# A change to a kernel

A Trainium2 kernel in Tile. Each change is traced through the code before it is run; then its result is given, and at the end why.

## The inputs

From the reference program:

~~~python
D_MODEL = 1024
BATCH = 1
SEQ = 256
DEPTH = 2
CHUNK = 64
Q_BLOCK = 128
ROPE_THETA = 10000.0
EPS = 1e-6
A_HEADS = 4
A_HEAD_DIM = 64
A_WIDTH = A_HEADS * 2 * A_HEAD_DIM
B_HEADS = 8
B_HEAD_DIM = 64
B_WIDTH = B_HEADS * B_HEAD_DIM
IDX_HEADS = 4
IDX_DIM = 64
TOPK_MAX = 256
C_HEADS = 8
C_HEAD_DIM = 64
C_WIDTH = C_HEADS * C_HEAD_DIM
C_LEFT_CHUNKS = 8
REL_CLIP = 256
N_EXPERTS = 16
N_GROUPS = 4
EXPERTS_PER_GROUP = N_EXPERTS // N_GROUPS
TOP_K = 2
D_FF_EXPERT = 512
N_BRANCHES = 3
IN_SIZES = (
    A_WIDTH, A_WIDTH, A_WIDTH,
    B_WIDTH, B_HEAD_DIM, B_HEAD_DIM,
    IDX_HEADS * IDX_DIM, IDX_DIM, IDX_HEADS,
    C_WIDTH, C_WIDTH, C_WIDTH,
    N_BRANCHES * D_MODEL,
)
IN_COLS = sum(IN_SIZES)
kernel_name = "hybrid_gated_diff_dsa_chunkband_grouped_moe"
~~~

The reference program's inputs, by name, type and shape:

~~~text
x: float32 [1, 256, 1024]
c: float32 [1, 1024]
positions: int32 [1, 256]
norm1_g: float32 [2, 1024]
norm2_g: float32 [2, 1024]
w_mod: float32 [2, 1024, 6144]
b_mod: float32 [2, 6144]
w_in: float32 [2, 1024, 7108]
lambda_q1: float32 [2, 64]
lambda_k1: float32 [2, 64]
lambda_q2: float32 [2, 64]
lambda_k2: float32 [2, 64]
a_norm_g: float32 [2, 128]
c_rel_bias: float32 [2, 8, 513]
w_branch_a: float32 [2, 512, 1024]
w_branch_b: float32 [2, 512, 1024]
w_branch_c: float32 [2, 512, 1024]
w_out: float32 [2, 1024, 1024]
router_w: float32 [1024, 16]
router_b: float32 [16]
exp_w1: float32 [2, 16, 1024, 512]
exp_w3: float32 [2, 16, 1024, 512]
exp_w2: float32 [2, 16, 512, 1024]
final_g: float32 [1024]
~~~

## The kernel

This version passes the check below. Parts that the changes do not touch are left out, as marked.

~~~python
import math
from contextlib import ExitStack
import numpy as np
import concourse.bass as bass
import concourse.tile as tile
from concourse import mybir
from concourse.masks import make_identity
F32 = mybir.dt.float32
F32R = mybir.dt.float32r
BF16 = mybir.dt.bfloat16
I32 = mybir.dt.int32
AF = mybir.ActivationFunctionType
ALU = mybir.AluOpType
AX = mybir.AxisListType
PSUM = bass.MemoryType.PSUM
SP = mybir.EngineType.SP
L = 2
D = 1024
T = 256
KT = D // 128
NE = 16
FF = 512
EPS = 1e-6
NEG = -1.0e30
PICKED = -3.0e30
TWO_PI = 2.0 * math.pi
PI_A, PI_B, PI_C = 6.28125, 1.9350051879882812e-3, 3.01991598195675e-7
ROUND = 12582912.0
PI_SAFE = 3.1415925
COLS = {
# ... lines 31 to 34 left out
}
def _pack(parts):
    at, o = {}, 0
    for n, w in parts:
        at[n] = (o, o + w)
        o += w
    return at, o
SM, SM_W = _pack((("bmod", 96), ("n1", 16), ("n2", 16), ("fg", 8), ("rb", 16), ("ag", 2), ("rw", 128)))
EARLY, EARLY_W = _pack((("c", 8), ("inv", 32), ("lq", 256), ("lk", 256)))
N_DENSE = 3
HEAVY = list(range(3, 8))
HEAVY_W = [-(-(2 * T // (i + 1)) // 8) * 8 for i in HEAVY]
HEAVY_OFF = [sum(HEAVY_W[:j]) for j in range(len(HEAVY))]
HEAVY_GROUPS = [[0, 1], [2, 3, 4]]
LIGHT_OFF = sum(HEAVY_W)
LIGHT0 = 8
SLOTS = LIGHT_OFF + 64 * (NE - LIGHT0)
SEQ = ["D0", "L0", "H0", "H1", "L1", "D1", "H2", "L2", "H3", "D2", "H4", "L3"]
ORDER = ["gB0", "bi", "bq", "aq", "ak", "av", "cq", "ck", "cv", "gB1", "gA0", "gA1"]
RAW_BUFS = 6
RAW_EXTRA = 1
HALF_BUFS = 4
NEAR = 6
MOD_PLAN = [{3: (0, 4), 5: (0, 5), 7: (0, 6), 9: (0, 7), 11: (0, 8), 13: (0, 9), 15: (1, 0), 17: (1, 1)},
            {3: (1, 6), 5: (1, 7), 7: (1, 8), 9: (1, 9)}]
ROUTE_MODS = [[(1, 2), (1, 3), (0, 10), (0, 11)], [(1, 10), (1, 11)]]
EDGE_MODS = [4, 5]
FILL_A = 2
def expert_steps():
    steps, prev, rest = [], None, []
    for name in SEQ:
        outs = rest
        if prev is not None:
            outs = outs + [("out", prev, x) for x in range(3 if prev[0] == "D" else 5)]
        for x in range(4):
            steps.append(("in", name, x))
            n = 2 if x == 0 and rest else 1
            steps += outs[:n]
            outs = outs[n:]
        prev, rest = name, outs
    return steps + rest + [("out", prev, x) for x in range(3 if prev[0] == "D" else 5)]
class Unit:
    __slots__ = ("src", "n", "key", "tile", "slot", "halves", "block")
    def __init__(self, key, src, n=512, block=None):
        self.key, self.src, self.n, self.block = key, src, n, block
        self.tile, self.slot, self.halves = None, None, None
class Kernel:
    def __init__(self, ctx, tc, a):
        self.ctx, self.tc, self.a = ctx, tc, a
        self.nc = tc.nc
        self.g = ctx.enter_context(tc.tile_pool(name="g", bufs=1))
        self.ring = ctx.enter_context(tc.tile_pool(name="ring", bufs=1))
        self.ps = ctx.enter_context(tc.tile_pool(name="ps", bufs=1, space=PSUM))
        self.stream, self.issued = [], 0
        self.slots = [f"raw{i}" for i in range(RAW_BUFS)]
        self.e = None
        self.preps = []
        self.prep_at = 0
        self.ready = set()
        self.n_names = 0
    def nm(self, s):
        self.n_names += 1
        return f"{s}{self.n_names}"
    def psum(self, tag):
        return self.ps.tile([128, 512], F32, tag=tag, name=self.nm(tag), bufs={"mm": 3, "t": 2, "y": 3}[tag])
    def t(self, pool, shape, dt, tag, bufs=1):
        return pool.tile(shape, dt, tag=tag, name=self.nm(tag), bufs=bufs)
    def add(self, key, src, n=512, block=None, split=True):
        u = Unit(key, src, n, block)
        self.stream.append(u)
        if split:
            self.preps.append(u)
    def pump(self):
        while self.issued < len(self.stream):
            u = self.stream[self.issued]
            if u.block is not None and u.block not in self.ready:
                return
            fits = [x for x in self.slots if x[0] == "r" or u.block is not None]
            if not fits:
                return
            u.slot = fits[0]
            self.slots.remove(u.slot)
            u.tile = self.t(self.ring if u.slot[0] == "r" else self.e, [128, 4, 512], F32, u.slot)
            self.nc.sync.dma_start(u.tile[:, :, :u.n], u.src())
            self.issued += 1
    def raw(self, key):
        for u in self.stream:
            if u.key == key:
                assert u.tile is not None, key
                return u
        raise KeyError(key)
    def release(self, u):
        if u.slot[0] == "r" or self.e is not None:
            self.slots.append(u.slot)
        self.pump()
    def prep_one(self):
# ... lines 131 to 140 left out
        hi = self.t(self.ring, [128, 2, 512], F32R, "hi", HALF_BUFS)
        lo = self.t(self.ring, [128, 2, 512], F32R, "lo", HALF_BUFS)
# ... lines 143 to 148 left out
        return True
    def split_to(self, u, h, ahead=2):
        want = 2 * self.preps.index(u) + h
        ahead = min(ahead, 2 * len(self.preps) - 1 - want)
        while self.prep_at <= want:
            assert self.prep_one(), u.key
        near = self.stream.index(u) + NEAR
        while self.prep_at <= want + ahead and self.stream.index(self.preps[self.prep_at // 2]) <= near:
            if not self.prep_one():
                break
        return u.halves[h]
    def prologue(self):
        nc, g, a = self.nc, self.g, self.a
        t = self.t
        tmp = self.tc.tile_pool(name="pro", bufs=1)
# ... lines 164 to 168 left out
        S = {k: self.sm[:, o:e] for k, (o, e) in SM.items()}
# ... lines 170 to 173 left out
        self.xT = t(g, [128, KT, T], F32, "xT")
# ... lines 175 to 178 left out
        self.ones = t(g, [128, 128], F32, "ones")
# ... lines 180 to 200 left out
        cs = t(pro, [128, 8], F32, "cs")
# ... lines 202 to 241 left out
        tmp.__exit__(None, None, None)
        self.mod = [t(g, [128, 6, 8], F32, f"mod{l}") for l in range(L)]
        self.scale = [[t(g, [128, 8], F32, f"sc{l}{j}") for j in range(2)] for l in range(L)]
    def mod_matmul(self, l, c):
        nc = self.nc
        acc = self.psum("mm")
        for h in range(2):
            u = self.raw(("mod", l, c, h))
            for q in range(4):
                nc.tensor.matmul(acc[32 * q:32 * q + 32], self.cact[:, 4 * h + q, :], u.tile[:, q, :],
                                 start=(h == 0), stop=(h == 1), tile_position=(0, 32 * q), skip_group_check=True)
            self.release(u)
        sb = self.t(self.g, [128, 512], F32, "modsb", 2)
        nc.scalar.copy(sb, acc)
        return sb
    def mod_finish(self, l, c, sb):
        nc = self.nc
        tp = self.psum("t")
        for b in range(4):
            nc.tensor.transpose(tp[:, 128 * b:128 * b + 128], sb[:, 128 * b:128 * b + 128], self.ident)
        j, k0 = divmod(4 * c, 8)
        out = self.mod[l][:, j, k0:k0 + 4]
        nc.vector.tensor_reduce(out, tp.rearrange("p (b q r) -> p b q r", b=4, q=4)[:, :, :, 0], axis=AX.X, op=ALU.add)
        o = SM["bmod"][0] + 48 * l + 4 * c
        nc.vector.tensor_add(out, out, self.sm[:, o:o + 4])
        if j in (1, 4):
            o = SM["n1" if j == 1 else "n2"][0] + 8 * l + k0
            nc.vector.scalar_tensor_tensor(self.scale[l][j // 4][:, k0:k0 + 4], out, 1.0, self.sm[:, o:o + 4],
                                           op0=ALU.add, op1=ALU.mult)
    def mod_chunk(self, l, c):
        self.mod_finish(l, c, self.mod_matmul(l, c))
    def table(self, func):
        self.nc.scalar.activation(self.junk, self.eps, func)
    def sum_squares(self, acc, k, router=False):
        nc = self.nc
        for tt in range(2 if router else 0):
            nc.tensor.matmul(acc[:, 17 * tt:17 * tt + 16], self.xT[:, k, 128 * tt:128 * tt + 128], self.srw[:, k],
                             start=(k == 0 and tt == 0), stop=(k == KT - 1), skip_group_check=True)
        sq = self.t(self.g, [128, T], F32, "uv", 2)
        nc.scalar.activation(sq, self.xT[:, k], AF.Square)
        for tt in range(2):
            nc.tensor.matmul(acc[:, 17 * tt + 16:17 * tt + 17], sq[:, 128 * tt:128 * tt + 128], self.ones[:, 0:1],
                             start=(k == 0 and tt == 0 and not router), stop=(k == KT - 1), skip_group_check=True)
    def rstd(self, acc):
        nc = self.nc
        r = self.t(self.g, [128, 2], F32, "rst")
        nc.scalar.activation(r, acc[:, :34].rearrange("p (a e) -> p a e", a=2)[:, :, 16], AF.Sqrt, bias=self.eps,
                             scale=1.0 / D)
        nc.vector.reciprocal(r, r)
        return r
    def spread(self, r):
        nc = self.nc
        std = self.t(self.g, [128, T], F32, "std")
        for tt in range(2):
            nc.vector.tensor_scalar(std[:, 128 * tt:128 * tt + 128], self.ident, r[:, tt:tt + 1], None, op0=ALU.mult)
        ps = self.psum("t")
        nc.tensor.matmul(ps[:, :T], self.ones, std, start=True, stop=True)
        return ps[:, :T]
    def router_terms(self, l):
        nc = self.nc
        rw = self.S["rw"].rearrange("p (k e) -> p k e", k=KT)
        self.srw = self.t(self.g, [128, KT, 16], F32, "srw")
        nc.vector.tensor_tensor(self.srw, rw, self.scale[l][1].unsqueeze(2).to_broadcast([128, KT, 16]), op=ALU.mult)
        srs = self.t(self.g, [128, T], F32, "uv", 2)[:, :128]
        nc.vector.tensor_tensor(srs.rearrange("p (k e) -> p k e", k=KT), rw, self.mod[l][:, 3].unsqueeze(2).to_broadcast([128, KT, 16]), op=ALU.mult)
        tp = self.psum("t")
        nc.tensor.matmul(tp[:, :128], self.ones, srs, start=True, stop=True)
        self.cst = self.t(self.g, [128, 16], F32, "cst")
        nc.vector.tensor_reduce(self.cst, tp[:, :128].rearrange("p (k e) -> p e k", k=KT), axis=AX.X, op=ALU.add)
    def modulate(self, rstd, scale, shift):
        nc = self.nc
        self.uh = self.t(self.g, [128, KT, T], F32R, "uh")
        self.ul = self.t(self.g, [128, KT, T], F32R, "ul")
        low = None
        for k in range(KT):
            v = self.t(self.g, [128, T], F32, "uv", 2)
            nc.vector.scalar_tensor_tensor(v, self.xT[:, k], scale[:, k:k + 1], rstd, op0=ALU.mult, op1=ALU.mult)
            sh = shift[:, k:k + 1]
            nc.scalar.activation(self.uh[:, k], v, AF.Identity, bias=sh)
            if low is not None:
                self.low_part(*low)
            low = (k, v, sh)
            if k == KT - 1:
                self.low_part(*low)
            if k % 2:
                yield
    def u_parts(self):
        return [[x[:, k] for k in range(KT)] for x in (self.uh, self.ul)]
    def low_part(self, k, v, sh):
        self.nc.vector.scalar_tensor_tensor(self.ul[:, k], v, sh, self.uh[:, k].bitcast(F32), op0=ALU.add,
                                            op1=ALU.subtract)
    def by_token(self, key, outs):
        nc = self.nc
        for h in range(2):
            u = self.raw((*key, h))
            for q in range(2):
                hi, lo = self.split_to(u, q)
                for tt in range(2):
                    o = outs[tt][:, :u.n]
                    for k in range(2):
                        kk = 4 * h + 2 * q + k
                        uh = self.uh[:, kk, 128 * tt:128 * tt + 128]
                        ul = self.ul[:, kk, 128 * tt:128 * tt + 128]
                        nc.tensor.matmul(o, uh, hi[:, k, :u.n], start=(kk == 0), stop=False)
                        nc.tensor.matmul(o, uh, lo[:, k, :u.n], start=False, stop=False)
                        nc.tensor.matmul(o, ul, hi[:, k, :u.n], start=False, stop=(kk == 7))
            yield
    def by_channel(self, key, outs, mh, ml):
        nc = self.nc
        for h in range(2):
            u = self.raw((*key, h))
            for q in range(2):
                hi, lo = self.split_to(u, q)
                for b in range(4):
                    o = outs[b // 2][:, T * (b % 2):T * (b % 2) + T]
                    cs = slice(128 * b, 128 * b + 128)
                    for k in range(2):
                        kk = 4 * h + 2 * q + k
                        nc.tensor.matmul(o, hi[:, k, cs], mh[kk], start=(kk == 0 and b % 2 == 0), stop=False,
                                         skip_group_check=True)
                        nc.tensor.matmul(o, hi[:, k, cs], ml[kk], start=False, stop=False, skip_group_check=True)
                        nc.tensor.matmul(o, lo[:, k, cs], mh[kk], start=False, stop=(kk == 7),
                                         skip_group_check=True)
            yield
    def rope(self, ps, tt, n):
        nc = self.nc
        nh = n // 64
        r = self.t(self.w, [128, 512], F32, "rope", 2)
        s = self.t(self.w, [128, 512], F32, "rope_s", 1)
        v = ps[:, :n].rearrange("p (h e) -> p h e", e=64)
        rv = r[:, :n].rearrange("p (h e) -> p h e", e=64)
        sv = s[:, :n].rearrange("p (h e) -> p h e", e=64)
        nc.vector.tensor_mul(rv, v, self.cos[:, tt].unsqueeze(1).to_broadcast([128, nh, 64]))
        nc.vector.tensor_mul(sv[:, :, 0:32], v[:, :, 32:64],
                             self.sin[:, tt, 0:32].unsqueeze(1).to_broadcast([128, nh, 32]))
        nc.vector.tensor_mul(sv[:, :, 32:64], v[:, :, 0:32],
                             self.sin[:, tt, 32:64].unsqueeze(1).to_broadcast([128, nh, 32]))
        return r, s
    def to_channels(self, r, dst, tt):
        nc = self.nc
        tp = self.psum("t")
        for b in range(4):
            nc.tensor.transpose(tp[:, 128 * b:128 * b + 128], r[:, 128 * b:128 * b + 128], self.ident)
        nc.scalar.copy(dst[:, :, 128 * tt:128 * tt + 128], tp.rearrange("p (b q) -> p b q", b=4))
    def post_rope(self, outs):
        rs = []
        for tt in range(2):
            r, s = self.rope(outs[tt], tt, 512)
            self.nc.vector.tensor_add(r, r, s)
            rs.append(r)
        return rs
    def post_bi(self, outs):
        nc = self.nc
        self.vB = self.t(self.w, [128, 2, 64], F32, "vB")
# ... lines 396 to 417 left out
    def hide(self, v, qt):
        nk = 256 if qt else 128
        self.nc.vector.memset(v[0:64, :, nk - 64:nk], NEG)
    def pick(self, qt):
        nc = self.nc
        nk = 256 if qt else 128
        s = self.scores(qt, self.qkB, (1, 2), self.qkB, lambda b: 3)
        rel = self.t(self.w, [128, 2, 512], F32, "p", 2)
        for r in range(2):
            nc.scalar.activation(rel[:, r, :2 * nk], s[r][:, :2 * nk], AF.Relu)
        sc = self.t(self.w, [128, T], F32, f"sc{qt}")
        for h in range(4):
            v = rel[:, h % 2, nk * (h // 2):nk * (h // 2) + nk]
            w = self.iw[:, qt, h:h + 1]
            if h == 0:
                nc.vector.tensor_scalar(sc[:, :nk], v, w, None, op0=ALU.mult)
            else:
                nc.vector.scalar_tensor_tensor(sc[:, :nk], v, w, sc[:, :nk], op0=ALU.mult, op1=ALU.add)
        self.hide(sc[:, :nk].unsqueeze(1), qt)
        self.sc[qt] = sc
    def top(self, qt, rounds):
        nc = self.nc
        nk = 256 if qt else 128
        sc = self.sc[qt][:, :nk]
        for _ in range(rounds):
            m8 = self.t(self.w, [128, 8], F32, "m8", 2)
            nc.vector.max(m8, sc)
            nc.vector.match_replace(sc, m8, sc, PICKED)
    def top_mask(self, qt):
        nk = 256 if qt else 128
        sc = self.sc[qt][:, :nk]
        self.nc.vector.tensor_scalar(sc, sc, 0.5 * (NEG + PICKED), NEG, op0=ALU.is_gt, op1=ALU.mult)
# ... lines 450 to 532 left out
        nc.scalar.activation(rs, self.ssA, AF.Sqrt, bias=self.eps, scale=1.0 / 128.0)
# ... lines 534 to 538 left out
    def turn_a(self):
# ... lines 540 to 542 left out
        for qt in range(2):
# ... lines 544 to 549 left out
            nc.vector.scalar_tensor_tensor(yl[:, :, qs], tv, g, yh[:, :, qs].bitcast(F32), op0=ALU.mult,
                                           op1=ALU.subtract)
    def branch(self, br, c, first, last):
        nc = self.nc
        u = self.raw(("br", self.l, br, c))
        yh, yl = self.y[br]
        halves = [self.split_to(u, 0, 3), self.split_to(u, 1)]
        for d in range(2):
            o = self.psum("mm")
            for e in range(2):
                oo = o[:, T * e:T * e + T]
                cs = slice(128 * (2 * d + e), 128 * (2 * d + e) + 128)
                for b in range(4):
                    hi, lo = halves[b // 2]
                    nc.tensor.matmul(oo, hi[:, b % 2, cs], yh[:, b], start=(b == 0), stop=False)
                    nc.tensor.matmul(oo, hi[:, b % 2, cs], yl[:, b], start=False, stop=False)
                    nc.tensor.matmul(oo, lo[:, b % 2, cs], yh[:, b], start=False, stop=(b == 3))
            ks = slice(4 * c + 2 * d, 4 * c + 2 * d + 2)
            gate = self.sg[br][:, ks]
            nc.vector.tensor_mul(gate, gate, o.rearrange("p (e t) -> p e t", e=2))
            if not first:
                m = self.sg[self.acc][:, ks]
                nc.vector.tensor_add(m, m, gate)
                if last:
                    nc.scalar.copy(self.mh[c][:, 2 * d:2 * d + 2], m)
                    nc.vector.tensor_sub(self.ml[c][:, 2 * d:2 * d + 2], m, self.mh[c][:, 2 * d:2 * d + 2].bitcast(F32))
    def mixers(self, l):
        nc, a = self.nc, self.a
        self.l = l
        w = self.w
        self.sc, self.y, self.sg = {}, {}, {}
        t = self.t
        after = {}
        def at(step, fn):
            after.setdefault(step, []).append(fn)
        order = ORDER
        step_of = {c: 2 * i for i, c in enumerate(order)}
        held = {}
        self.ssA = t(w, [128, 2, 4], F32, "ssA")
        def post(c):
            outs = held[c]
            if c == "bi":
                held["r_bi"] = self.post_bi(outs)
            elif c in ("bq", "aq", "ak"):
                held["r_" + c] = self.post_rope(outs)
            elif c in ("av", "cv"):
                v = t(w, [128, 2, 512], F32, "v")
                setattr(self, "v" + c[0].upper(), v)
                for tt in range(2):
                    nc.scalar.copy(v[:, tt], outs[tt])
            elif c in ("cq", "ck"):
                v = t(w, [128, 4, T], F32, c[1], 2 if c[1] == "q" else 1)
                setattr(self, c[1] + "C", v)
                for d in range(2):
                    nc.scalar.copy(v[:, 2 * d:2 * d + 2], outs[d].rearrange("p (e t) -> p e t", e=2))
            else:
                br, i = c[1], int(c[2])
                if i == 0:
                    self.sg[br] = t(w, [128, KT, T], F32, "sg", 2)
                for d in range(2):
                    k = 4 * i + 2 * d
                    nc.scalar.copy(self.sg[br][:, k:k + 2], outs[d].rearrange("p (e t) -> p e t", e=2))
        def flip(c):
            if c == "bi":
                dst = self.qkB = t(w, [128, 4, T], F32, "qkB")
            else:
                dst = t(w, [128, 4, T], F32, c[1], 2 if c[1] == "q" else 1)
                setattr(self, c[1] + c[0].upper(), dst)
            for tt in range(2):
                self.to_channels(held["r_" + c][tt], dst, tt)
        def new_y(br):
            self.y[br] = (t(w, [128, 4, T], F32R, "yh", 3), t(w, [128, 4, T], F32R, "yl", 3))
        for c in ("bi", "bq", "aq", "ak"):
            at(step_of[c] + 2, lambda c=c: flip(c))
        at(5, lambda: self.pick(1))
        at(5, lambda: self.pick(0))
        at(6, lambda: self.top(1, 4))
        at(7, lambda: self.top(1, 4))
        at(7, lambda: self.top(0, 4))
        at(8, lambda: self.top(0, 4))
        at(8, lambda: (self.top_mask(0), self.top_mask(1)))
        state = {}
        def job(name, br, qt, blocks, s0):
            def first():
                q = {"A": lambda: self.qA, "B": lambda: self.qB, "C": lambda: self.qC}[br]()
                k = {"A": lambda: self.kA, "B": lambda: self.qkB, "C": lambda: self.kC}[br]()
                s = self.scores(qt, q, blocks, k, (lambda b: 0) if br == "B" else (lambda b: b))
                state[name] = self.softmax(br, qt, blocks, s)
            at(s0 + 2, lambda: state.__setitem__(name, self.turn(br, state[name])))
            at(s0 + 3, lambda: self.values(br, qt, blocks, state.pop(name)))
            at(s0, first)
        def load_bias():
            self.bias = t(w, [128, 8, T], F32, "bias")
            nc.sync.dma_start(self.bias, a["bias"][l])
# ... lines 644 to 658 left out
        job("C2", "C", 1, (2, 3), 19)
        job("C0", "C", 0, (0, 1, 2, 3), 20)
        mods = MOD_PLAN[l]
        step = 0
        for i, c in enumerate(order):
            held[c] = [self.psum("mm") for _ in range(2)]
            gen = (self.by_token if c in ("bi", "bq", "aq", "ak", "av", "cv") else
                   lambda key, outs: self.by_channel(key, outs, *self.u_parts()))(("in", l, c), held[c])
            for _ in gen:
                last = step == step_of[c] + 1
                if last:
                    post(c)
                for fn in after.get(step, ()):
                    fn()
                if step - 1 in mods:
                    self.mod_finish(*mods[step - 1], held.pop("mod"))
                if step in mods:
                    held["mod"] = self.mod_matmul(*mods[step])
                step += 1
        n = step
        done = [s for s in after if s >= n]
        def drain():
            for s in sorted(done):
                for fn in after[s]:
                    fn()
        if done:
            drain()
        for br in ("B", "A"):
            nc.scalar.activation(self.sg[br], self.sg[br], AF.Sigmoid)
        self.acc = "B"
        self.branch("B", 0, True, False)
        self.branch("B", 1, True, False)
        self.branch("A", 0, False, False)
        self.branch("A", 1, False, False)
        self.router_terms(l)
        for c in ("gC0", "gC1"):
            outs = [self.psum("mm") for _ in range(2)]
            for _ in self.by_channel(("in", l, c), outs, *self.u_parts()):
                pass
            if c == "gC0":
                self.sg["C"] = t(w, [128, KT, T], F32, "sg", 2)
# ... lines 700 to 705 left out
            else:
                self.table(AF.Sqrt)
            self.branch("C", int(c[2]), False, True)
        rt = self.psum("y")
        for oc in range(2):
            outs = [self.psum("mm") for _ in range(2)]
            for _ in self.by_channel(("out", l, oc), outs, *[[x[k // 4][:, k % 4] for k in range(KT)]
                                                             for x in (self.mh, self.ml)]):
                pass
            for b in range(4):
                k = 4 * oc + b
                nc.vector.scalar_tensor_tensor(self.xT[:, k], outs[b // 2][:, T * (b % 2):T * (b % 2) + T],
                                               self.mod[l][:, 2, k:k + 1], self.xT[:, k], op0=ALU.mult, op1=ALU.add)
                self.sum_squares(rt, k, True)
        return rt
    def route(self, l, rt, fill):
        nc, e = self.nc, self.e
        t = self.t
        S = self.S
        late = []
        def more(n=1):
            for _ in range(n):
                if fill:
                    if len(late) == 2:
                        lc, sb = late.pop(0)
                        self.mod_finish(*lc, sb)
                    lc = fill.pop(0)
                    late.append((lc, self.mod_matmul(*lc)))
        rv = rt[:, :34].rearrange("p (a e) -> p a e", a=2)
        rst = self.rstd(rt)
        lg = t(e, [128, 2, 16], F32, "lg")
        for tt in range(2):
            nc.vector.scalar_tensor_tensor(lg[:, tt], rv[:, tt, 0:16], rst[:, tt:tt + 1], self.cst, op0=ALU.mult,
                                           op1=ALU.add)
        self.aff = aff = t(e, [128, 2, 16], F32, "aff")
        nc.scalar.activation(aff, lg, AF.Sigmoid)
        self.table(AF.Silu)
        std = self.spread(rst)
        more(FILL_A)
        sel = t(e, [128, 2, 16], F32, "rsel")
        nc.vector.tensor_add(sel, aff, S["rb"].unsqueeze(1).to_broadcast([128, 2, 16]))
        s4 = sel.rearrange("p a (g i) -> p (a g) i", i=4)
# ... lines 748 to 770 left out
        nc.vector.tensor_scalar(maskb, sel, 0.5 * (NEG + PICKED), None, op0=ALU.is_lt)
        cnt = self.psum("mm")
        for tt in range(2):
            nc.tensor.matmul(cnt[:, :16], self.ones_bf, maskb[:, tt], start=(tt == 0), stop=(tt == 1))
        key = t(e, [128, 16], F32, "key")
        nc.vector.scalar_tensor_tensor(key, cnt[:, :16], 32.0, self.down16, op0=ALU.mult, op1=ALU.add)
        order = t(e, [128, 16], F32, "order")
        nc.vector.max(order[:, 0:8], key)
        nc.vector.match_replace(key, order[:, 0:8], key, NEG)
        nc.vector.max(order[:, 8:16], key)
        self.who = t(e, [128, 16], I32, "whoi")
        nc.vector.tensor_copy(self.who, order)
        nc.vector.tensor_scalar(self.who, self.who, 15, 15, op0=ALU.bitwise_and, op1=ALU.bitwise_xor)
        self.regs = {}
        self.ready.add(l)
        self.pump()
        for _ in self.modulate(std, self.scale[l][1], self.mod[l][:, 3]):
            if fill:
                more()
        for lc, sb in late:
            self.mod_finish(*lc, sb)
        assert not fill
    def places(self):
        nc, e = self.nc, self.e
        t = self.t
        aff, maskb = self.aff, self.maskb
        mask = t(e, [128, 2, 16], F32, "mask")
        nc.vector.tensor_copy(mask, maskb)
        who = t(e, [128, 16], F32, "who")
        nc.vector.tensor_copy(who, self.who)
        big = t(e, [128, 16, 16], F32, "big")
        at = t(e, [128, 16, 16], F32, "at")
        nc.vector.tensor_tensor(at, who.unsqueeze(2).to_broadcast([128, 16, 16]),
                                self.up16.unsqueeze(1).to_broadcast([128, 16, 16]), op=ALU.is_equal)
        comb = t(e, [128, 2, 16], F32, "comb")
        wsum = t(e, [128, 2], F32, "wsum")
        nc.vector.tensor_mul(comb, aff, mask)
        nc.vector.tensor_reduce(wsum, comb, axis=AX.X, op=ALU.add)
        nc.vector.reciprocal(wsum, wsum)
        nc.vector.tensor_tensor(comb, comb, wsum.unsqueeze(2).to_broadcast([128, 2, 16]), op=ALU.mult)
        self.combp = t(e, [128, 2, 16], F32, "combp")
        maskp = t(e, [128, 2, 16], F32, "maskp")
        for src, dst in ((mask, maskp), (comb, self.combp)):
            for tt in range(2):
                nc.vector.tensor_tensor(big, at, src[:, tt].unsqueeze(1).to_broadcast([128, 16, 16]), op=ALU.mult)
                nc.vector.tensor_reduce(dst[:, tt], big, axis=AX.X, op=ALU.add)
        nc.vector.tensor_copy(maskb, maskp)
        yield
        rk = self.psum("t")
        nc.tensor.matmul(rk[:, 0:16], self.tri, maskb[:, 0], start=True, stop=True)
        nc.tensor.matmul(rk[:, 16:32], self.ones_bf, maskb[:, 0], start=True, stop=False)
        nc.tensor.matmul(rk[:, 16:32], self.tri, maskb[:, 1], start=False, stop=True)
        rank2 = t(e, [128, 2, 16], F32, "rank2")
        nc.vector.scalar_tensor_tensor(rank2, maskp, -1024.0, rk[:, :32].rearrange("p (a e) -> p a e", a=2),
                                       op0=ALU.mult, op1=ALU.add)
        self.comb2 = t(e, [128, 2, 32], F32R, "comb2")
        nc.scalar.copy(self.comb2[:, :, 0:16], self.combp)
        nc.vector.tensor_sub(self.comb2[:, :, 16:32], self.combp, self.comb2[:, :, 0:16].bitcast(F32))
        self.oh = t(e, [128, 2, SLOTS], F32R, "oh")
        for tt in range(2):
            nc.vector.tensor_tensor(self.oh[:, tt, LIGHT_OFF:].rearrange("p (i s) -> p i s", s=64),
                                    self.slot[:, 0:64].unsqueeze(1).to_broadcast([128, NE - LIGHT0, 64]),
                                    rank2[:, tt, LIGHT0:].unsqueeze(2).to_broadcast([128, NE - LIGHT0, 64]),
                                    op=ALU.is_equal)
        yield
        for tt in range(2):
            for j, i in enumerate(HEAVY):
                o, wd = HEAVY_OFF[j], HEAVY_W[j]
                nc.vector.tensor_scalar(self.oh[:, tt, o:o + wd], self.slot[:, :wd], rank2[:, tt, i:i + 1], None,
                                        op0=ALU.is_equal)
        yield
    def reg(self, i):
        if i not in self.regs:
            self.regs[i] = self.nc.values_load(self.who[0:1, i:i + 1], engines=(SP,), min_val=0, max_val=NE - 1)
        return self.regs[i]
# ... lines 846 to 891 left out
        tp = self.psum("t")
# ... lines 893 to 904 left out
    def silu(self, p1, w):
        sil = self.t(self.e, [128, FF], F32, "sil", 2)
        self.nc.scalar.activation(sil[0:w], p1[0:w], AF.Silu)
        return sil
    def gated(self, sil, p3, weights):
        g = self.t(self.e, [128, FF], F32, "gg", 2)
        for r, col in weights:
            self.nc.vector.scalar_tensor_tensor(g[r], sil[r], col, p3[r], op0=ALU.mult, op1=ALU.mult)
        return g
    def residual(self, l, k, ps):
        nc = self.nc
        for b in range(2):
            nc.vector.scalar_tensor_tensor(self.xT[:, k + b], ps[:, T * b:T * b + T], self.mod[l][:, 5, k + b:k + b + 1],
                                           self.xT[:, k + b], op0=ALU.mult, op1=ALU.add)
    def turn_g(self, g, w, dst_h, dst_l, off):
        nc = self.nc
        tp = self.psum("t")
# ... lines 922 to 1007 left out
    def keep_y(self, o, c, w, yh, yl):
        cs = slice(512 * c, 512 * c + 512)
        self.nc.scalar.copy(yh[0:w, cs], o[0:w])
        self.nc.vector.tensor_sub(yl[0:w, cs], o[0:w], yh[0:w, cs].bitcast(F32))
# ... lines 1012 to 1085 left out
        gens = {}
# ... lines 1087 to 1090 left out
        outs = {"D": self.dense_out, "H": self.heavy_out, "L": self.light_out}
        for at, (what, name, x) in enumerate(expert_steps()):
# ... lines 1093 to 1109 left out
    def plan(self):
        a = self.a
        def block(w, r0, c0, n=512):
            return lambda: w[r0:r0 + 512, c0:c0 + n].rearrange("(k p) n -> p k n", p=128)
        def mod(l, c):
            for h in range(2):
                self.add(("mod", l, c, h), block(a["w_mod"][l], 512 * h, 512 * c), split=False)
        def proj(l, c):
            c0, n = COLS[c]
            for h in range(2):
                self.add(("in", l, c, h), block(a["w_in"][l], 512 * h, c0, n), n)
        order = ORDER
        for l in range(L):
            if l == 0:
                for c in range(4):
                    mod(0, c)
            for i, c in enumerate(order):
                c0, n = COLS[c]
                for h in range(2):
                    self.add(("in", l, c, h), block(a["w_in"][l], 512 * h, c0, n), n)
                    s = 2 * i + h
                    if s in MOD_PLAN[l]:
                        mod(*MOD_PLAN[l][s])
            for br in ("b", "a"):
                for c in range(2):
                    self.add(("br", l, br.upper(), c), block(a["w_branch_" + br][l], 0, 512 * c))
            for c in range(2):
                proj(l, f"gC{c}")
# ... lines 1138 to 1143 left out
            def expert(i, wn, h, split, l=l):
                def src():
                    r = self.reg(i)
                    if wn == "w2":
                        v = a["exp_w2"][l][bass.ds(r, 1), :, 512 * h:512 * h + 512]
                    else:
                        v = a["exp_" + wn][l][bass.ds(r, 1), 512 * h:512 * h + 512, :]
                    return v.rearrange("o (k p) n -> p (o k) n", p=128)
                self.add(("ex", l, i, wn, h), src, block=l, split=split)
# ... lines 1153 to 1160 left out
            if l == 0:
                for c in EDGE_MODS:
                    mod(1, c)
    def warm(self, n):
        for _ in range(n):
            self.prep_one()
    def build(self):
        nc, tc = self.nc, self.tc
        self.plan()
        self.prologue()
        acc = self.psum("y")
        for k in range(KT):
            self.sum_squares(acc, k)
        rstd = self.spread(self.rstd(acc))
        for c in range(4):
            self.mod_chunk(0, c)
        for l in range(L):
            m = self.mod[l]
            for _ in self.modulate(rstd, self.scale[l][0], m[:, 0]):
                self.warm(1)
            with tc.tile_pool(name=f"w{l}", bufs=1) as self.w:
                rt = self.mixers(l)
            with tc.tile_pool(name=f"e{l}", bufs=1) as self.e:
                self.slots += [f"x{i}" for i in range(RAW_EXTRA)]
                self.route(l, rt, list(ROUTE_MODS[l]))
                self.experts(l)
                self.slots = [x for x in self.slots if x[0] == "r"]
            self.e = None
            acc = self.psum("y")
            late = [(c, self.mod_matmul(1, c)) for c in (EDGE_MODS if l == 0 else ())]
            for k in range(KT):
                self.sum_squares(acc, k)
            rstd = self.spread(self.rstd(acc))
            for c, sb in late:
                self.mod_finish(1, c, sb)
        fg = self.S["fg"]
# ... lines 1197 to 1201 left out
def kernel(**inputs):
# ... lines 1203 to 1205 left out
    def cols(v):
        return v.reshape(-1, 128).T
    inv = (10000.0 ** (-np.arange(32) / 32)).astype(np.float32)
    rw = f["router_w"].reshape(KT, 128, NE).transpose(1, 0, 2)
    parts = {
        "c": cols(f["c"][0]), "bmod": cols(f["b_mod"].reshape(-1)), "n1": cols(f["norm1_g"].reshape(-1)),
        "n2": cols(f["norm2_g"].reshape(-1)), "fg": cols(f["final_g"]),
        "rb": np.broadcast_to(f["router_b"], (128, NE)), "ag": f["a_norm_g"].T,
        "inv": np.broadcast_to(inv, (128, 32)), "rw": rw.reshape(128, -1),
        "lq": np.broadcast_to(np.stack([f["lambda_q1"], f["lambda_q2"]], 1).reshape(-1), (128, 256)),
# ... lines 1216 to 1229 left out
    aps = {k[3:-5]: nc.dram_tensor(k, v.shape, mybir.dt.from_np(v.dtype), kind="ExternalInput").ap()
           for k, v in arrays.items()}
    aps["out"] = nc.dram_tensor("out_0_dram", (D, T), F32, kind="ExternalOutput").ap()
# ... lines 1233 to 1239 left out
~~~

## The check

Each version is built for the chip and then run in the instruction-level simulator with its race detector on. The run must end, and the outputs must be finite and agree with the reference within bounds. A version can fail by a data race, a semaphore race, a deadlock, NaN or inf, wrong values, a read of memory that it has not written, or a refusal by the build. The simulator fills memory that was never written with NaN and refuses most reads of bytes that still belong to an earlier tile. Tile gives a tile its slot at its first write; tiles of one tag take their slots in the order in which the code first writes them, while other ready work may be reordered; a deadlock over slots is found when the kernel is built. The race detector takes semaphore waits and drains, with what follows from them, as order. Queue order serves between TensorE's matmuls and transposes, except in the row-tile case below; on another engine it does not order a compute instruction's write after an earlier compute instruction's read, whatever the distance. It also counts as data races, when nothing orders them, two engines on one PSUM bank and 32-partition quadrant, reads included; two matmuls from different row tiles of one tiling mode into one bank and quadrant; and two Pool instructions in which different Q7 cores both read or both write the same 16 partitions, the cores being counted from each operand's start partition. A wait on an engine's compute instruction covers its earlier compute instructions. Most reads of SBUF or PSUM bytes last written under another tensor's name are refused, padding included.

## Change 1, to the kernel above

~~~diff
--- before.py
+++ after.py
@@ -59,7 +59,7 @@
             {3: (1, 6), 5: (1, 7), 7: (1, 8), 9: (1, 9)}]
 ROUTE_MODS = [[(1, 2), (1, 3), (0, 10), (0, 11)], [(1, 10), (1, 11)]]
 EDGE_MODS = [4, 5]
-FILL_A = 2
+START_MODS, SPLIT_MODS, N_SPLIT = [0, 2], [1, 3], 3
 def expert_steps():
     steps, prev, rest = [], None, []
     for name in SEQ:
@@ -73,6 +73,9 @@
             outs = outs[n:]
         prev, rest = name, outs
     return steps + rest + [("out", prev, x) for x in range(3 if prev[0] == "D" else 5)]
+def half_order(l):
+    n = N_SPLIT if l == 0 else 0
+    return ([(c, 0) for c in ORDER[:n]] + [(c, 1) for c in ORDER[:n]] + [(c, h) for c in ORDER[n:] for h in range(2)])
 class Unit:
     __slots__ = ("src", "n", "key", "tile", "slot", "halves", "block")
     def __init__(self, key, src, n=512, block=None):
@@ -242,17 +245,19 @@
         tmp.__exit__(None, None, None)
         self.mod = [t(g, [128, 6, 8], F32, f"mod{l}") for l in range(L)]
         self.scale = [[t(g, [128, 8], F32, f"sc{l}{j}") for j in range(2)] for l in range(L)]
-    def mod_matmul(self, l, c):
-        nc = self.nc
-        acc = self.psum("mm")
+    def mod_matmul(self, l, c, tag="mm"):
+        nc = self.nc
+        acc = self.psum(tag)
         for h in range(2):
             u = self.raw(("mod", l, c, h))
             for q in range(4):
                 nc.tensor.matmul(acc[32 * q:32 * q + 32], self.cact[:, 4 * h + q, :], u.tile[:, q, :],
                                  start=(h == 0), stop=(h == 1), tile_position=(0, 32 * q), skip_group_check=True)
             self.release(u)
+        return acc
+    def mod_copy(self, acc):
         sb = self.t(self.g, [128, 512], F32, "modsb", 2)
-        nc.scalar.copy(sb, acc)
+        self.nc.scalar.copy(sb, acc)
         return sb
     def mod_finish(self, l, c, sb):
         nc = self.nc
@@ -268,8 +273,8 @@
             o = SM["n1" if j == 1 else "n2"][0] + 8 * l + k0
             nc.vector.scalar_tensor_tensor(self.scale[l][j // 4][:, k0:k0 + 4], out, 1.0, self.sm[:, o:o + 4],
                                            op0=ALU.add, op1=ALU.mult)
-    def mod_chunk(self, l, c):
-        self.mod_finish(l, c, self.mod_matmul(l, c))
+    def mod_chunk(self, l, c, tag="mm"):
+        self.mod_finish(l, c, self.mod_copy(self.mod_matmul(l, c, tag)))
     def table(self, func):
         self.nc.scalar.activation(self.junk, self.eps, func)
     def sum_squares(self, acc, k, router=False):
@@ -302,10 +307,12 @@
         rw = self.S["rw"].rearrange("p (k e) -> p k e", k=KT)
         self.srw = self.t(self.g, [128, KT, 16], F32, "srw")
         nc.vector.tensor_tensor(self.srw, rw, self.scale[l][1].unsqueeze(2).to_broadcast([128, KT, 16]), op=ALU.mult)
-        srs = self.t(self.g, [128, T], F32, "uv", 2)[:, :128]
+        self.srs = srs = self.t(self.g, [128, T], F32, "uv", 2)[:, :128]
         nc.vector.tensor_tensor(srs.rearrange("p (k e) -> p k e", k=KT), rw, self.mod[l][:, 3].unsqueeze(2).to_broadcast([128, KT, 16]), op=ALU.mult)
+    def router_shift(self):
+        nc = self.nc
         tp = self.psum("t")
-        nc.tensor.matmul(tp[:, :128], self.ones, srs, start=True, stop=True)
+        nc.tensor.matmul(tp[:, :128], self.ones, self.srs, start=True, stop=True)
         self.cst = self.t(self.g, [128, 16], F32, "cst")
         nc.vector.tensor_reduce(self.cst, tp[:, :128].rearrange("p (k e) -> p e k", k=KT), axis=AX.X, op=ALU.add)
     def modulate(self, rstd, scale, shift):
@@ -346,22 +353,30 @@
                         nc.tensor.matmul(o, uh, lo[:, k, :u.n], start=False, stop=False)
                         nc.tensor.matmul(o, ul, hi[:, k, :u.n], start=False, stop=(kk == 7))
             yield
-    def by_channel(self, key, outs, mh, ml):
-        nc = self.nc
+    def by_channel(self, key, outs, mh, ml, done=None):
+        nc = self.nc
+        def part(b, q, h, hi, lo):
+            o = outs[b // 2][:, T * (b % 2):T * (b % 2) + T]
+            cs = slice(128 * b, 128 * b + 128)
+            for k in range(2):
+                kk = 4 * h + 2 * q + k
+                nc.tensor.matmul(o, hi[:, k, cs], mh[kk], start=(kk == 0 and b % 2 == 0), stop=False,
+                                 skip_group_check=True)
+                nc.tensor.matmul(o, hi[:, k, cs], ml[kk], start=False, stop=False, skip_group_check=True)
+                nc.tensor.matmul(o, lo[:, k, cs], mh[kk], start=False, stop=(kk == 7), skip_group_check=True)
         for h in range(2):
             u = self.raw((*key, h))
-            for q in range(2):
-                hi, lo = self.split_to(u, q)
+            if h == 1 and done is not None:
+                halves = [self.split_to(u, 0, 1), self.split_to(u, 1)]
                 for b in range(4):
-                    o = outs[b // 2][:, T * (b % 2):T * (b % 2) + T]
-                    cs = slice(128 * b, 128 * b + 128)
-                    for k in range(2):
-                        kk = 4 * h + 2 * q + k
-                        nc.tensor.matmul(o, hi[:, k, cs], mh[kk], start=(kk == 0 and b % 2 == 0), stop=False,
-                                         skip_group_check=True)
-                        nc.tensor.matmul(o, hi[:, k, cs], ml[kk], start=False, stop=False, skip_group_check=True)
-                        nc.tensor.matmul(o, lo[:, k, cs], mh[kk], start=False, stop=(kk == 7),
-                                         skip_group_check=True)
+                    for q in range(2):
+                        part(b, q, h, *halves[q])
+                    done(b)
+            else:
+                for q in range(2):
+                    hi, lo = self.split_to(u, q)
+                    for b in range(4):
+                        part(b, q, h, hi, lo)
             yield
     def rope(self, ps, tt, n):
         nc = self.nc
@@ -573,7 +588,7 @@
                 if last:
                     nc.scalar.copy(self.mh[c][:, 2 * d:2 * d + 2], m)
                     nc.vector.tensor_sub(self.ml[c][:, 2 * d:2 * d + 2], m, self.mh[c][:, 2 * d:2 * d + 2].bitcast(F32))
-    def mixers(self, l):
+    def mixers(self, l, parts):
         nc, a = self.nc, self.a
         self.l = l
         w = self.w
@@ -582,8 +597,7 @@
         after = {}
         def at(step, fn):
             after.setdefault(step, []).append(fn)
-        order = ORDER
-        step_of = {c: 2 * i for i, c in enumerate(order)}
+        last = {c: i for i, (c, h) in enumerate(half_order(l)) if h == 1}
         held = {}
         self.ssA = t(w, [128, 2, 4], F32, "ssA")
         def post(c):
@@ -620,7 +634,7 @@
         def new_y(br):
             self.y[br] = (t(w, [128, 4, T], F32R, "yh", 3), t(w, [128, 4, T], F32R, "yl", 3))
         for c in ("bi", "bq", "aq", "ak"):
-            at(step_of[c] + 2, lambda c=c: flip(c))
+            at(last[c] + 1, lambda c=c: flip(c))
         at(5, lambda: self.pick(1))
         at(5, lambda: self.pick(0))
         at(6, lambda: self.top(1, 4))
@@ -659,22 +673,32 @@
         job("C2", "C", 1, (2, 3), 19)
         job("C0", "C", 0, (0, 1, 2, 3), 20)
         mods = MOD_PLAN[l]
-        step = 0
-        for i, c in enumerate(order):
-            held[c] = [self.psum("mm") for _ in range(2)]
-            gen = (self.by_token if c in ("bi", "bq", "aq", "ak", "av", "cv") else
-                   lambda key, outs: self.by_channel(key, outs, *self.u_parts()))(("in", l, c), held[c])
-            for _ in gen:
-                last = step == step_of[c] + 1
-                if last:
-                    post(c)
-                for fn in after.get(step, ()):
-                    fn()
-                if step - 1 in mods:
-                    self.mod_finish(*mods[step - 1], held.pop("mod"))
-                if step in mods:
-                    held["mod"] = self.mod_matmul(*mods[step])
-                step += 1
+        for _ in range(2 if l == 0 else 4):
+            next(parts)
+            self.warm(1)
+        gens = {}
+        tags = iter(("mm", "mm", "mm", "y", "y", "y") if l == 0 else ())
+        for step, (c, h) in enumerate(half_order(l)):
+            if h == 0:
+                held[c] = [self.psum(next(tags, "mm")) for _ in range(2)]
+                key = ("in", l, c)
+                gens[c] = (self.by_token(key, held[c]) if c in ("bi", "bq", "aq", "ak", "av", "cv") else
+                           self.by_channel(key, held[c], *self.u_parts()))
+            next(gens[c])
+            if h == 1:
+                post(c)
+            for fn in after.get(step, ()):
+                fn()
+            if step - 1 in mods:
+                self.mod_finish(*mods[step - 1], held.pop("mod"))
+            if step in mods:
+                held["mod"] = self.mod_copy(self.mod_matmul(*mods[step]))
+            if l == 0 and step == N_SPLIT - 1:
+                for m in SPLIT_MODS:
+                    self.mod_chunk(0, m, "t")
+                for _ in parts:
+                    self.warm(1)
+        step += 1
         n = step
         done = [s for s in after if s >= n]
         def drain():
@@ -685,12 +709,13 @@
             drain()
         for br in ("B", "A"):
             nc.scalar.activation(self.sg[br], self.sg[br], AF.Sigmoid)
+        self.router_terms(l)
         self.acc = "B"
         self.branch("B", 0, True, False)
         self.branch("B", 1, True, False)
         self.branch("A", 0, False, False)
         self.branch("A", 1, False, False)
-        self.router_terms(l)
+        self.router_shift()
         for c in ("gC0", "gC1"):
             outs = [self.psum("mm") for _ in range(2)]
             for _ in self.by_channel(("in", l, c), outs, *self.u_parts()):
@@ -709,30 +734,37 @@
         rt = self.psum("y")
         for oc in range(2):
             outs = [self.psum("mm") for _ in range(2)]
-            for _ in self.by_channel(("out", l, oc), outs, *[[x[k // 4][:, k % 4] for k in range(KT)]
-                                                             for x in (self.mh, self.ml)]):
-                pass
-            for b in range(4):
+            def done(b):
                 k = 4 * oc + b
                 nc.vector.scalar_tensor_tensor(self.xT[:, k], outs[b // 2][:, T * (b % 2):T * (b % 2) + T],
                                                self.mod[l][:, 2, k:k + 1], self.xT[:, k], op0=ALU.mult, op1=ALU.add)
-                self.sum_squares(rt, k, True)
+                if k:
+                    self.sum_squares(rt, k - 1, True)
+            for _ in self.by_channel(("out", l, oc), outs, *[[x[k // 4][:, k % 4] for k in range(KT)]
+                                                             for x in (self.mh, self.ml)], done):
+                pass
+        self.sum_squares(rt, KT - 1, True)
         return rt
     def route(self, l, rt, fill):
         nc, e = self.nc, self.e
         t = self.t
         S = self.S
-        late = []
-        def more(n=1):
-            for _ in range(n):
-                if fill:
-                    if len(late) == 2:
-                        lc, sb = late.pop(0)
-                        self.mod_finish(*lc, sb)
-                    lc = fill.pop(0)
-                    late.append((lc, self.mod_matmul(*lc)))
+        held, late = [], []
+        def more():
+            if fill:
+                lc = fill.pop(0)
+                held.append((lc, self.mod_matmul(*lc)))
+        def settle():
+            while held:
+                lc, acc = held.pop(0)
+                late.append((lc, self.mod_copy(acc)))
+        def finish():
+            while late:
+                lc, sb = late.pop(0)
+                self.mod_finish(*lc, sb)
         rv = rt[:, :34].rearrange("p (a e) -> p a e", a=2)
         rst = self.rstd(rt)
+        more()
         lg = t(e, [128, 2, 16], F32, "lg")
         for tt in range(2):
             nc.vector.scalar_tensor_tensor(lg[:, tt], rv[:, tt, 0:16], rst[:, tt:tt + 1], self.cst, op0=ALU.mult,
@@ -741,7 +773,7 @@
         nc.scalar.activation(aff, lg, AF.Sigmoid)
         self.table(AF.Silu)
         std = self.spread(rst)
-        more(FILL_A)
+        more()
         sel = t(e, [128, 2, 16], F32, "rsel")
         nc.vector.tensor_add(sel, aff, S["rb"].unsqueeze(1).to_broadcast([128, 2, 16]))
         s4 = sel.rearrange("p a (g i) -> p (a g) i", i=4)
@@ -772,6 +804,7 @@
         cnt = self.psum("mm")
         for tt in range(2):
             nc.tensor.matmul(cnt[:, :16], self.ones_bf, maskb[:, tt], start=(tt == 0), stop=(tt == 1))
+        settle()
         key = t(e, [128, 16], F32, "key")
         nc.vector.scalar_tensor_tensor(key, cnt[:, :16], 32.0, self.down16, op0=ALU.mult, op1=ALU.add)
         order = t(e, [128, 16], F32, "order")
@@ -784,11 +817,18 @@
         self.regs = {}
         self.ready.add(l)
         self.pump()
-        for _ in self.modulate(std, self.scale[l][1], self.mod[l][:, 3]):
-            if fill:
-                more()
-        for lc, sb in late:
-            self.mod_finish(*lc, sb)
+        parts = self.modulate(std, self.scale[l][1], self.mod[l][:, 3])
+        next(parts)
+        finish()
+        more()
+        more()
+        next(parts)
+        settle()
+        next(parts)
+        finish()
+        self.warm(2)
+        for _ in parts:
+            self.warm(1)
         assert not fill
     def places(self):
         nc, e = self.nc, self.e
@@ -1118,18 +1158,18 @@
             c0, n = COLS[c]
             for h in range(2):
                 self.add(("in", l, c, h), block(a["w_in"][l], 512 * h, c0, n), n)
-        order = ORDER
         for l in range(L):
             if l == 0:
-                for c in range(4):
+                for c in START_MODS:
                     mod(0, c)
-            for i, c in enumerate(order):
+            for s, (c, h) in enumerate(half_order(l)):
                 c0, n = COLS[c]
-                for h in range(2):
-                    self.add(("in", l, c, h), block(a["w_in"][l], 512 * h, c0, n), n)
-                    s = 2 * i + h
-                    if s in MOD_PLAN[l]:
-                        mod(*MOD_PLAN[l][s])
+                self.add(("in", l, c, h), block(a["w_in"][l], 512 * h, c0, n), n)
+                if s in MOD_PLAN[l]:
+                    mod(*MOD_PLAN[l][s])
+                if l == 0 and s == N_SPLIT - 1:
+                    for m in SPLIT_MODS:
+                        mod(0, m)
             for br in ("b", "a"):
                 for c in range(2):
                     self.add(("br", l, br.upper(), c), block(a["w_branch_" + br][l], 0, 512 * c))
@@ -1172,14 +1212,12 @@
         for k in range(KT):
             self.sum_squares(acc, k)
         rstd = self.spread(self.rstd(acc))
-        for c in range(4):
+        for c in START_MODS:
             self.mod_chunk(0, c)
         for l in range(L):
-            m = self.mod[l]
-            for _ in self.modulate(rstd, self.scale[l][0], m[:, 0]):
-                self.warm(1)
+            self.warm(2)
             with tc.tile_pool(name=f"w{l}", bufs=1) as self.w:
-                rt = self.mixers(l)
+                rt = self.mixers(l, self.modulate(rstd, self.scale[l][0], self.mod[l][:, 0]))
             with tc.tile_pool(name=f"e{l}", bufs=1) as self.e:
                 self.slots += [f"x{i}" for i in range(RAW_EXTRA)]
                 self.route(l, rt, list(ROUTE_MODS[l]))
@@ -1187,7 +1225,7 @@
                 self.slots = [x for x in self.slots if x[0] == "r"]
             self.e = None
             acc = self.psum("y")
-            late = [(c, self.mod_matmul(1, c)) for c in (EDGE_MODS if l == 0 else ())]
+            late = [(c, self.mod_copy(self.mod_matmul(1, c))) for c in (EDGE_MODS if l == 0 else ())]
             for k in range(KT):
                 self.sum_squares(acc, k)
             rstd = self.spread(self.rstd(acc))
~~~

### Trace

1. The hunks, in order.
   - Constants: `FILL_A` goes; `START_MODS`, `SPLIT_MODS`, `N_SPLIT` come. `half_order(l)` lists (column, half).
   - `mod_matmul` takes a PSUM tag and returns the bank; `mod_copy` does the ScalarE copy to `modsb`; `mod_chunk` chains them.
   - `router_terms` splits off `router_shift` ("t", `cst`) and keeps `self.srs` ("uv").
   - `by_channel` gets `part` and a `done` path for h=1.
   - `mixers` takes the `modulate` generator `parts`. Flips are keyed on `last`; layer 0 outputs use tags mm, mm, mm, y, y, y; the second part of `parts` runs after step 2.
   - `router_terms` moves ahead of the branches. The output projection updates `xT` in `done(b)`, with `sum_squares` one k behind.
   - `route`: mods go through `more`, `settle`, `finish`; `parts` is stepped by hand.
   - `plan` and `build` follow the same order.

2. Step numbers. ORDER has 12 names, so there are 24 steps.
   - Layer 0: gB0, bi, bq h=0 at steps 0, 1, 2 and h=1 at 3, 4, 5; aq at 6 and 7; ak at 8 and 9. `last[c] + 1` flips bi at 5, bq at 6, aq at 8, ak at 10.
   - Does `pick(1)` at step 5 run before `qkB` exists? The flips are registered in the `for c in ("bi", ...)` loop above the `at(5, ...)` lines, so bi's flip comes first in list 5. `post("bi")` ran at step 4.
   - Layer 1: last is 1, 3, 5, 7, 9, the old numbers.

3. PSUM tags in layer 0. gB0 holds mm, mm; bi holds mm and y; bq holds y, y. Could `mod_matmul(0, 4)` at step 3 lack an mm bank? `post("gB0")` is written earlier in step 3 and its copies read both banks, freeing two. Step 4 frees bi's and step 5 frees bq's before `pick` asks `scores` for banks. The tags of `scores` are left out.

4. Tag "t" has two slots. `rstd` is the PSUM result of `spread`, and the later trips of `modulate` still read it. Does `self.mod_chunk(0, m, "t")` at step 2 starve? One slot stays with `rstd`. The chunk's bank is written, copied to `modsb` and dead; then `mod_finish` takes a "t" tile for the transposes and the reduce ends it. Only one extra tile is live at a time, and nothing in steps 0 to 2 as printed holds another. The slots suffice.

5. Which modulation chunks does each half need? `divmod(4 * c, 8)` gives chunk 0: j=0, k 0..3; chunk 1: j=0, k 4..7; chunk 2: j=1, k 0..3; chunk 3: j=1, k 4..7. START_MODS supplies shift and scale for k 0..3, and SPLIT_MODS those for k 4..7 before `for _ in parts`. Those operands are ready.

6. What has `parts` written after `for _ in range(2 if l == 0 else 4): next(parts)` with l=0? The generator by hand:
   - k=0: `uh[0]`; `low` is None; low becomes 0.
   - k=1: `uh[1]`; low_part(0) writes `ul[0]`; low becomes 1; yield 1.
   - k=2: `uh[2]`; `ul[1]`; low becomes 2.
   - k=3: `uh[3]`; `ul[2]`; low becomes 3; yield 2.
   The generator stands there with `low = (3, v, sh)`. `ul[:, 3]` is written only on trip k=4, since the flush `if k == KT - 1` fires only at k=7.

7. Who reads `ul[:, 3]` before that? Step 0 is (gB0, 0): `by_channel` with h=0 takes the else path. At q=1, k=1, `kk = 4 * h + 2 * q + k` is 3, and `nc.tensor.matmul(o, hi[:, k, cs], ml[kk], ...)` reads `ml[3]`, which is `self.ul[:, 3]`. Steps 1 and 2 are bi and bq through `by_token`, where `ul = self.ul[:, kk, ...]` with kk=3 goes into `nc.tensor.matmul(o, ul, hi[:, k, :u.n], ...)`. The third `next` on `parts` is inside `if l == 0 and step == N_SPLIT - 1`, after step 2.

8. Can anything cover the gap? `modulate` lies outside the changed hunks, so its one-trip lag stands. `self.warm(1)` only prepares weight halves. The "ul" tile is created by this generator, so layer 0 is its first use and no earlier instruction writes column block 3 under that name. Reordering does not help: the write is later in code than the read, so tracking orders it as a write after a read. Hence 256 fp32r values in each partition are read unwritten, in the first input product. Such bytes hold the NaN fill.

9. Does the same lag bite elsewhere? Layer 1 calls `next` four times: k=7 flushes `ul[7]` before the last yield, so it is complete. `route` exhausts `parts` before the experts. Both are whole.

10. The `done` path. Each bank's start=True is at kk=0 with b even, in the h=0 pass; the h=1 pass has none, so clearing cannot strike a neighbour's sum. VectorE reads `outs[0]` for b=0 while TensorE goes on to b=1 in that bank; Tile serializes a same-bank pair of engines. `sum_squares(rt, k - 1, True)` runs for k 1..7 and then once for KT - 1, so all eight are counted, with start at 0. `halves` keeps two pairs of the four `HALF_BUFS`.

11. `route` and the router. Two held mm banks plus `cnt` make three, and `settle()` frees the held ones afterwards. Two further `more()` calls empty layer 0's list of four; layer 1's two are used before `modulate`, so `assert not fill` holds. `self.srs` in "uv" is read by `router_shift` before any printed later uv tile. Chunks 6 to 9, which `router_terms` needs in layer 0, are finished by step 14. The mm users in left-out lines 748 to 770 cannot be judged.

12. Weighing. Slot, bank and numbering questions close on printed lines. The read of `ul[:, 3]` in layer 0, step 0, happens on every schedule and is met before any later place. It should surface as a read of unwritten memory; the nearest alternative report is the NaN that this read would carry into gB0, bi and bq.

Verdict before the run: it reads memory that it has not written, or goes out of bounds (chance of passing: 3 in 100).

### Result

The version read memory that it had not written, or went out of bounds.

~~~text
RuntimeError: Attempt to read data for sbuf tensor ul70_259 (id: 69) accessed memory that's uninitialized
~~~

## Trying a fix

Steps 6 and 7 found this fault. The message's `ul70_259` is the `ul` tile of layer 0, whose column block 3 is still pending in `low` at the second yield. A repair must complete both low parts at every yield, for either layer and for `route`.

~~~diff
--- before.py
+++ after.py
@@ -329,7 +329,7 @@
                 self.low_part(*low)
             low = (k, v, sh)
-            if k == KT - 1:
+            if k % 2:
                 self.low_part(*low)
-            if k % 2:
+                low = None
                 yield
     def u_parts(self):
~~~

After two yields `ul` holds blocks 0 to 3, exactly what the three h=0 products read; the last two yields add 4 to 7. Each block is still written once, and at most two `uv` tiles are live. The patch adds no tile. The remaining risk lies in what the first fault hid: six weight halves prepared before layer 1 against four buffers, and bank users in left-out lines of `route`. Neither shows a cycle in printed code. Chance of passing: 87 in 100.

The patched version passed the check.

The run confirms that the patched version passes; it was not run on a chip. The patch cures the fault and gives up the lag only across yields: block 3's low part now comes before the yield. The forecast's "six weight halves prepared before layer 1" is loose to the point of error: two `prep_one` calls come before `mixers` and four inside it, six calls in all, and what `prep_one` did with them rests on left-out lines. The demand that a repair must complete both low parts at every yield, "for either layer and for `route`", is too strict: only the second yield of layer 0 is followed by readers of a pending block, while layer 1 and `route` run the generator through k=7, whose flush was there already, before anything reads `ul`.

## Why change 1 failed

The deciding rule, that a matmul may not read operand bytes that nothing has written, comes from the message and the check. Before the change, `build` ran `modulate` to its end before `mixers`, and `if k == KT - 1` flushed the last part, so the lag left nothing pending.

A chip would be harmed: by the code, the matmul adds leftover SBUF bytes times the weights to a projection, and the late write follows that read in program order (not run).

The trace in hindsight. The verdict before the run was right, and by the true cause. Steps 6 and 7 decided it, and both hold: one stepped the generator by hand, the other matched what was pending against the first reader. The result settles the kind of report that step 12 weighed: a read of uninitialized bytes, not the NaN that the read would carry. Steps 3, 4 and 11 leave the bank use of left-out lines open, so step 12's sentence that the slot and bank questions "close on printed lines" claims too much; the patched version keeps the slot, bank and router arrangement they judged, and it passed.

To carry over. When a generator that used to be run to its end is instead stepped part way before its results are read, list what each yield leaves pending, and compare it with everything that is read before the generator is stepped again.
